# A change to a kernel

A Trainium2 kernel in raw Bass. Each change is traced through the code before it is run; then its result is given, and at the end why.

## The inputs

From the reference program:

~~~python
D_MODEL = 1024
BATCH = 1
SEQ = 1024
DEPTH = 1
PLE_DIM = 256
EPS = 1e-6
GLA_HEADS = 4
GLA_DK = 64
GLA_DV = 128
GLA_RANK = 16
GLA_TAU = 16.0
GLA_CHUNK = 64
GLA_WIDTH = GLA_HEADS * GLA_DV
NSA_HEADS = 8
NSA_KV_HEADS = 2
NSA_GROUP = NSA_HEADS // NSA_KV_HEADS
NSA_DH = 64
NSA_WIDTH = NSA_HEADS * NSA_DH
NSA_KVW = NSA_KV_HEADS * NSA_DH
CMP_LEN = 32
CMP_STRIDE = 16
CMP_HIDDEN = 2 * NSA_DH
SLC_BLOCK = 64
SLC_TOPN = 16
WINDOW = 512
Q_BLOCK = 128
N_BRANCH = 3
ROPE_THETA = 500000.0
ROPE_DIM = NSA_DH // 4
MIX_WIDTH = GLA_WIDTH + NSA_WIDTH
SPLIT_SIZES = [
    GLA_HEADS * GLA_DK,
    GLA_HEADS * GLA_DK,
    GLA_WIDTH,
    GLA_RANK,
    GLA_WIDTH,
    NSA_WIDTH,
    NSA_KVW, NSA_KVW,
    NSA_KVW, NSA_KVW,
    NSA_KVW, NSA_KVW,
    NSA_HEADS * N_BRANCH,
    NSA_WIDTH,
]
IN_WIDTH = int(sum(SPLIT_SIZES))
SPLIT_POINTS = [int(v) for v in np.cumsum(SPLIT_SIZES)[:-1]]
kernel_name = "hymba_gla_nsa_sandwich_ple"
_drawn_inputs = setup_inputs
def setup_inputs(seed: int = 0) -> dict:
    key = jax.random.key(seed)
    ks = jax.random.split(key, 24)
    f32 = jnp.float32
    def nrm(k, shape, scale):
        return jax.random.normal(k, shape, f32) * scale
    def gain(k, shape):
        return 1.0 + 0.01 * jax.random.normal(k, shape, f32)
    L = DEPTH
    return {
        "x": nrm(ks[0], (BATCH, SEQ, D_MODEL), 1.0),
        "p": nrm(ks[1], (DEPTH, BATCH, SEQ, PLE_DIM), 1.0),
        "pre_norm": gain(ks[2], (L, D_MODEL)),
        "w_in": nrm(ks[3], (L, D_MODEL, IN_WIDTH), D_MODEL ** -0.5),
        "gla_a_up": nrm(ks[4], (L, GLA_RANK, GLA_HEADS * GLA_DK), GLA_RANK ** -0.5),
        "gla_a_bias": nrm(ks[5], (L, GLA_HEADS * GLA_DK), 0.1),
        "gla_out_norm": gain(ks[6], (L, GLA_DV)),
        "cmp_pos_k": nrm(ks[7], (L, CMP_LEN, NSA_DH), 0.02),
        "cmp_w1_k": nrm(ks[8], (L, CMP_LEN * NSA_DH, CMP_HIDDEN), (CMP_LEN * NSA_DH) ** -0.5),
        "cmp_w2_k": nrm(ks[9], (L, CMP_HIDDEN, NSA_DH), CMP_HIDDEN ** -0.5),
        "cmp_pos_v": nrm(ks[10], (L, CMP_LEN, NSA_DH), 0.02),
        "cmp_w1_v": nrm(ks[11], (L, CMP_LEN * NSA_DH, CMP_HIDDEN), (CMP_LEN * NSA_DH) ** -0.5),
        "cmp_w2_v": nrm(ks[12], (L, CMP_HIDDEN, NSA_DH), CMP_HIDDEN ** -0.5),
        "w_out": nrm(ks[13], (L, MIX_WIDTH, D_MODEL), MIX_WIDTH ** -0.5),
        "post_norm": gain(ks[14], (L, D_MODEL)),
        "ple_proj": nrm(ks[15], (L, PLE_DIM, D_MODEL), PLE_DIM ** -0.5),
        "ple_gate": nrm(ks[16], (L, D_MODEL, D_MODEL), D_MODEL ** -0.5),
        "ple_norm": gain(ks[17], (L, D_MODEL)),
    }
def setup_inputs(seed=0):
    import zlib
    import numpy as np
    out = dict(_drawn_inputs(seed))
    spreads = {}
    factors = {'pre_norm': 4.432,
     'gla_out_norm': 46.924,
     'cmp_pos_k': 90.107,
     'cmp_pos_v': 157.159,
     'post_norm': 124.55,
     'ple_norm': 200.0,
     'gla_a_bias': 2.776}
    for name, (base, spread) in spreads.items():
        noise = np.random.default_rng([zlib.crc32(name.encode()), seed]).standard_normal(out[name].shape)
        drawn = base * np.exp(spread * noise) if base else spread * noise
        out[name] = __import__('jax').numpy.asarray(drawn.astype(out[name].dtype))
    for name, factor in factors.items():
        out[name] = (out[name] * factor).astype(out[name].dtype)
    return out
~~~

## The kernel

This version passes the check below. Parts that the changes do not touch are left out, as marked.

~~~python
from contextlib import ExitStack
import numpy as np
import concourse.bass as bass
from concourse import mybir
F32 = mybir.dt.float32
F32R = mybir.dt.float32r
BF16 = mybir.dt.bfloat16
U16 = mybir.dt.uint16
# ... lines 9 to 14 stand in the diff
KD = DM // P
EPS = 1e-6
GH, GDK, GDV, RANK = 4, 64, 128, 16
NH, NKV, DH = 8, 2, 64
GRP = NH // NKV
CLEN, CSTR = 32, 16
NCMP = (SEQ - CLEN) // CSTR + 1
CROWS = SEQ // CSTR + NCMP
WINDOW = 512
WT = WINDOW // P + 1
# ... lines 25 to 33 left out
M_WIN, M_CMP = SEQ, SEQ + WT * P
M_END = M_CMP + NCMP + 7 * 8 + 1
def shape_constants():
# ... lines 37 to 53 left out
    low = 0xF14A
# ... lines 55 to 72 left out
def build_program(nc, a):
    chunks = chunk_plan()
    cidx = {c[0]: i for i, c in enumerate(chunks)}
    piece0 = [sum(c[2] for c in chunks[:i]) for i in range(len(chunks) + 1)]
# ... lines 77 to 82 left out
        at = used[0]
        used[0] += int(kb * 1024)
        return at
    def sb(name, shape, dt, at):
        return nc.alloc_sbuf_tensor_at(name, shape, dt, offset=at)
# ... lines 88 to 92 left out
    R6 = region(32)
# ... lines 94 to 116 left out
    def sm(name, shape, dt=F32, size=4):
        n = size
        for s in shape[1:]:
            n *= s
        at = small[0]
        small[0] += (n + 31) // 32 * 32
        assert small[0] <= R8 + int(7.9 * 1024)
        return sb(name, shape, dt, at)
    CT = sm("consts", [P, C_END])
    gpre = sm("pre_gain", [P, KD])
    st = sm("stats", [P, 3, 8])
    st2 = sm("stats_gated", [P, 3, 8])
    GT = sm("gates", [P, NT, NH, 3])
    VC = sm("vc_hi_lo", [P, NKV, P], F32R)
    KCN = sm("kc_tok", [P, NKV, DH])
# ... lines 132 to 137 stand in the diff
    HC = sb("cmp_h", [P, 2, P], F32, R6 + 16384)
    HCT = sb("cmp_hT", [P, 2, 128], F32, R6 + 17408)
    SC = sb("cmp_sig", [P, 2, P], F32, R6 + 18432)
    GAU = sb("gla_a_up", [P, 256], F32, R4 + 20480)
    GGN = sb("gla_gain", [P, GDV], F32, R4 + 21504)
    GBI = sb("gla_bias", [P, 2], F32, R4 + 22016)
    GLS = sb("gla_softplus", [P, 2, SEQ], F32, R6)
# ... lines 145 to 159 left out
    QS = sb("qT_hi_lo", [P, NH, SEQ], F32R, R1)
    K1 = sb("kT_hi_hi", [P, 4, SEQ], F32R, R1 + 32768)
    K2 = sb("kT_lo_lo", [P, 4, SEQ], F32R, R1 + 49152)
    PSL = sb("p_slc", [P, 2, GRP, SEQ], F32, R3)
    PWN = sb("p_win", [P, 2, GRP, WT * P], F32, R4)
# ... lines 165 to 172 stand in the diff
    MGh = sb("mix_glaT_hi", [P, 4, SEQ], F32R, R1)
    MGl = sb("mix_glaT_lo", [P, 4, SEQ], F32R, R1 + 16384)
    MNh = sb("mix_nsaT_hi", [P, 4, SEQ], F32R, R6)
    MNl = sb("mix_nsaT_lo", [P, 4, SEQ], F32R, R6 + 16384)
    H = sb("h_tok", [P, NT, DM], F32, R1 + 32768)
# ... lines 178 to 190 left out
    PSUM = ctx.enter_context(nc.psum_tensor("psum", [P, 8, 512], F32))
    def bank(i):
        return PSUM[:, i, :]
    def sem(name):
        return ctx.enter_context(nc.semaphore(name))
# ... lines 196 to 231 left out
    s_mk = sem("masks_in")
# ... lines 233 to 259 left out
    s_gend = sem("gla_end")
    s_qtr = sem("qk_turned")
    s_qhi = sem("qk_hi")
    s_qlo = sem("qk_lo")
    s_qk = sem("scores")
# ... lines 265 to 270 stand in the diff
    s_pt = sem("probs_turned")
    s_phi = sem("pT_hi_made")
    s_plo = sem("pT_lo_made")
    s_pv = sem("pv_done")
    s_ob = sem("o_half_copied")
# ... lines 276 to 317 left out
    def wait_read(eng, c, b):
        eng.wait_ge(s_eva if reader(c, b) == "A" else s_evd, read_count[c, b])
    def wait_chunk_read(eng, c):
        last = {reader(c, b): b for b in range(chunks[c][3])}
        for b in last.values():
            wait_read(eng, c, b)
# ... lines 324 to 332 left out
    def wait_used(eng, i):
        c, k = piece[i]
        if k < final_piece(c):
            eng.wait_ge(s_wused, used_count[i])
        elif k == chunks[c][2] - 1:
            eng.wait_ge(s_bank, bank0[c + 1])
        else:
            eng.wait_ge(s_bank, bank0[c] + 4)
# ... lines 341 to 356 left out
    EARLY = 4
    TRING, ORING = 2, 2
    steps = [(kv, qt, br) for kv in range(NKV) for qt in qorder[kv] for br in range(3)]
    def span(qt, br):
        if br == 0:
            return 0, NCMP
        n = qt + 1 if br == 1 else min(qt + 1, WT)
        return (qt + 1 - n) * P, n * P
    units = []
    first_unit = []
    for s, (kv, qt, br) in enumerate(steps):
# ... lines 368 to 374 stand in the diff
        + [(kind, h, 1) for hs in ((0, 1), (2, 3)) for kind in "qk" for h in (hs if kind == "q" else (hs[0] // 2, hs[0] // 2 + 2))]
    first_half = 9
    stack_bank = [4, 5, 0, 2, 4, 5, 4, 5, 4] + [1, 3] * 4
    gate_bank = {"nzA": (1, 3, 0, 2), "nzB": (1, 3, 6, 7)}
    def buffer_free(s):
        if s < 6:
            return 0
        late = EARLY <= s // 3 < EARLY + 2 and s % 3 == 1
        return first_unit[s - 5 + late]
    def stacks_needed(step):
        kv, qt, br = step
        if qt >= NT // 2:
            return len(stacks)
        last = [("q", 2 * kv + 1, 0), ("c", 0, 0) if br == 0 else ("k", (br - 1) * NKV + kv, 0)]
        return max(stacks.index(x) for x in last) + 1
    def attention_timeline():
        ops, after = {}, {}
# ... lines 392 to 404 left out
        for u, (kind, _, half) in enumerate(stacks):
            before = [v for v in range(u) if stack_bank[v] == stack_bank[u]]
            ops["stack_turn", u] = "P", {"q": 450, "k": 1130, "c": 450}[kind], 0
            after["stack_turn", u] = [("stack_lo", v) for v in before[-1:]] \
                + [("gate_mm", KD - 1), ("gate_mul", u % 2)] * half
            ops["stack_hi", u] = "A", {"q": 1220, "k": 500, "c": 280}[kind], 0
            after["stack_hi", u] = [("stack_turn", u)]
            ops["stack_lo", u] = "V", {"q": 1420, "k": 600, "c": 280}[kind], 0
# ... lines 413 to 436 stand in the diff
            after["low", u] = [("high", u)]
            ops["values", u] = "P", 430, s
            after["values", u] = [("low", u), ("output", j - ORING), ("gate_mul", 3)]
        for j in range(2 * NT):
            ops["half", j] = "A", 600, 3 * j + 2
# ... lines 442 to 449 stand in the diff
        while len(line) < len(ops):
            best = None
            for rank, kind in enumerate(kinds):
                if not queue[kind]:
                    continue
                op = kind, queue[kind][0]
                deps = [d for d in after[op] if d in ops]
                if any(d not in end for d in deps):
                    continue
                eng, dur, s = ops[op]
# ... lines 460 to 464 left out
            eng, dur, _ = ops[op]
# ... lines 466 to 469 left out
    timeline = attention_timeline()
    scaled = {"V": s_normd, "A": s_norma, "P": s_norm}
    def probs(s):
        kv, qt, br = steps[s]
        if br == 2 and s // 3 < EARLY:
            return PSL[:, (s // 3) % 2, :, 512:1024]
        return (PCM, PSL, PWN)[br][:, (s // 3) % 2]
    def spread(copy, b):
        n, half = divmod(b - 2, 2)
        ps, t0 = bank(b), half * 512
        for kv in range(NKV):
# ... lines 481 to 487 left out
    def _(sp):
# ... lines 489 to 527 left out
        for i in range(piece0[1], piece0[cidx["woA"]]):
# ... lines 529 to 533 left out
            if i == piece0[cidx["nzB"]] + 4:
                sp.wait_ge(s_qtr, 4)
                sp.dma_start(MK[:], a["masks"]).then_inc(s_mk, 16)
# ... lines 537 to 557 left out
    def _(pe):
        pe.wait_ge(s_const, 32)
        for half in range(2):
# ... lines 561 to 569 left out
        def project(name, tokens, ready=None, begin=0):
            c = cidx[name]
            _, moving, kt, banks, _ = chunks[c]
            cuts = [(0, 48), (48, 176), (176, 304)] if name == "ag" else \
                [(m * P, (m + 1) * P) for m in range(4)]
            for k in range(kt):
# ... lines 576 to 578 left out
                kk, col = divmod(k, 2) if name in wide else (k, 0)
                first, final = kk == 0, k >= final_piece(c)
                xh, xl = tokens(kk)
                for b in range(4 * col, 4 * col + 4) if name in wide else range(banks):
# ... lines 583 to 588 left out
                    if moving:
                        lo, hi = cuts[b if name in gate_bank else b // 2]
                        ts = slice(0, 512) if name in gate_bank else slice(b % 2 * 512, b % 2 * 512 + 512)
                        ops = ((wh[:, lo:hi], xh[:, ts]), (wh[:, lo:hi], xl[:, ts]), (wl[:, lo:hi], xh[:, ts]))
                        out = bank(gate_bank[name][b] if name in gate_bank else b)[0:hi - lo, :]
                    else:
                        t = place(c, b)[0] if name in wide else b
                        ts = slice(t * P, t * P + P)
                        ops = ((xh[:, ts], wh), (xh[:, ts], wl), (xl[:, ts], wh))
# ... lines 598 to 724 left out
        def gate_piece(k):
# ... lines 726 to 729 left out
            for b in range(4):
                if k == 0 and b < 2:
                    wait_read(pe, cidx["nzA"], b)
                elif k == 0:
                    pe.wait_ge(s_oge, gate_bank["nzB"][b] + 1)
# ... lines 735 to 742 left out
        def stack_turn(u):
            kind, h, half = stacks[u]
            before = [v for v in range(u) if stack_bank[v] == stack_bank[u]]
            if before:
                pe.wait_ge(s_qlo, before[-1] + 1)
            elif half:
                wait_read(pe, cidx["nzB"], u - first_half)
# ... lines 750 to 753 left out
            for i in range(4):
# ... lines 755 to 758 left out
                elif kind == "k":
                    for r in (slice(0, 64), slice(64, 128)):
                        mm = pe.matmul(bank(stack_bank[u])[r, i * P:(i + 1) * P], KSW[:, t, h], ident,
                                       start=True, stop=True)
            if kind == "c":
                for kv in range(NKV):
                    for r in (slice(0, 64), slice(64, 128)):
# ... lines 766 to 790 stand in the diff
            kv, qt, br = steps[s]
            if i == 0:
                for e in sorted(set(scaler[br])):
                    pe.wait_ge(scaled[e], scaled_count(e, s))
            if u >= TRING:
                pe.wait_ge(s_plo, u - TRING + 1)
            else:
                pe.wait_ge(s_qlo, first_half)
# ... lines 799 to 802 left out
            mm.then_inc(s_pt, 1)
        def values(u):
            s, i = units[u]
            kv, qt, br = steps[s]
            first = br == 0
# ... lines 808 to 811 left out
            elif first:
                wait_read(pe, cidx["nzB"], 2 + j)
            pe.wait_ge(s_plo, u + 1)
            n = NCMP if br == 0 else P
            v = VC[0:n, kv] if br == 0 else VS[:, span(qt, br)[0] // P + i, br - 1, kv]
            pe.matmul(bank(6 + j % ORING), v, PTh[0:n, u % 4], start=first, stop=False)
            pe.matmul(bank(6 + j % ORING), v, PTl[0:n, u % 4], start=False, stop=last).then_inc(s_pv, 1)
# ... lines 819 to 824 stand in the diff
                values(n)
            elif kind == "gate_mm":
                gate_piece(n)
            elif kind == "stack_turn":
                stack_turn(n)
        pe.wait_ge(s_ttr, GRP * len(steps))
        for u in range(8):
            if u == 6:
                pe.wait_ge(s_oev, 2 * NT)
            for i in range(4):
                t = 4 * (u % 2) + i
                mm = pe.transpose(bank(u)[:, i * P:(i + 1) * P], GZ[:, t, (u // 2) * P:(u // 2 + 1) * P], ident)
            mm.then_inc(s_mtr, 1)
        def mixed(k):
# ... lines 839 to 860 left out
        def turned_h(group):
            def tokens(k):
                pe.wait_ge(s_hlo, KD * group + k + 1)
# ... lines 864 to 870 left out
        project("ppA", turned_p, lambda b: pe.wait_ge(s_hlo, KD + b + 1))
# ... lines 872 to 886 left out
    def _(act):
        chain = [0]
        def link(ins):
            chain[0] += 1
            ins.then_inc(s_a, 1)
            act.wait_ge(s_a, chain[0])
# ... lines 893 to 903 left out
        for u in range(2 * KD):
# ... lines 905 to 909 left out
            act.activation(XTh[:, k, half * 512:half * 512 + 512], bank(u % 8), ACT.Copy,
                           scale=gpre[:, k:k + 1]).then_inc(s_xhi, 1)
        def read_out(c, banks=None):
            name = chunks[c][0]
            for b in banks or range(chunks[c][3]):
                ps, done = bank(b), bank0[c] + b + 1
                mine = reader(c, b) == "A"
                out = None
                if name in plain and mine:
                    act.wait_ge(s_bank, done)
                    scale = 1.0
                    if name == "gqk":
                        out = GQK[:, b // 2, b % 2 * 512:b % 2 * 512 + 512]
                        scale = GDK ** -0.5 if b < 4 else 1.0
# ... lines 924 to 970 left out
        def decay_exponents(lev):
# ... lines 972 to 974 left out
            act.activation(halves(x, z, False), halves(x, z, False), ACT.Exp, scale=1.0 / 16).then_inc(s_dec_e, 1)
        def decays_from_start():
            act.wait_ge(s_lv, 10)
            act.activation(XB[1][:], GB[:], ACT.Exp, scale=1.0 / 16).then_inc(s_dec_t, 1)
            act.activation(GBL[:], GB[:].rearrange("p c (t j) -> p c t j", j=P)[:, :, :, P - 1], ACT.Exp,
                           scale=1.0 / 16)
        def decays_to_end():
            act.wait_ge(s_ddk, 1)
            act.activation(XB[2][:], XB[2][:], ACT.Exp, scale=1.0 / 16).then_inc(s_dec_t, 1)
# ... lines 984 to 1036 left out
        def gate_sigmoid(b):
# ... lines 1038 to 1043 left out
            act.activation(SG[:, b % 2], bank(gate_bank["nzB"][b]), ACT.Sigmoid).then_inc(s_sig, 1)
        def stack_hi(u):
            kind, h, half = stacks[u]
            act.wait_ge(s_qtr, u + 1)
            cols, ps = slice(half * 512, half * 512 + 512), bank(stack_bank[u])
# ... lines 1049 to 1051 left out
            elif kind == "k":
                ins = act.activation(K1[:, h, cols], ps, ACT.Copy)
            else:
                ins = act.activation(KC1[:, :, 0:NCMP], ps[:, 0:P].rearrange("p (c j) -> p c j", c=2)[:, :, 0:NCMP],
                                     ACT.Copy)
            ins.then_inc(s_qhi, 1)
        def exponent(n):
# ... lines 1059 to 1067 stand in the diff
            act.wait_ge(s_pt, u + 1)
            if u >= 4:
                act.wait_ge(s_pv, u - 3)
            act.activation(PTh[0:n, u % 4], bank(4 + u % TRING)[0:n], ACT.Copy).then_inc(s_phi, 1)
        def output_half(j):
# ... lines 1073 to 1076 left out
        def scale_act(n):
            s, g = divmod(n, GRP)
            nk = span(*steps[s][1:])[1]
            act.wait_ge(s_rg, s + 1)
            x = probs(s)[:, g, 0:nk]
            act.activation(x, x, ACT.Copy, scale=RG[:, n:n + 1]).then_inc(s_norma, 1)
# ... lines 1083 to 1088 stand in the diff
                tile_hi(n)
            elif kind == "half":
                output_half(n)
            elif kind == "gate_hi":
                split_hi(piece0[cidx["nzB"]] + n)
            elif kind == "gate_sig":
# ... lines 1095 to 1120 left out
        def turn_h(group):
            for k in range(KD):
                act.wait_ge(s_htr, KD * group + k + 1)
# ... lines 1124 to 1146 left out
    def _(pool):
        def inverse_rms(mean_eps, out, total, n, width, done):
            pool.tensor_scalar(mean_eps, total, 1.0 / n, EPS, ALU.mult, ALU.add).then_inc(s_mean, 1)
# ... lines 1150 to 1155 left out
        for group in range(2):
            ts = slice(4 * group, 4 * group + 4)
            pool.wait_ge(s_a, sum(t < ts.stop for t in SUM_ACT))
            pool.wait_ge(s_ssq_d, sum(t < ts.stop for t in SUM_DVE))
            inverse_rms(st[:, 1, ts], st[:, 2, ts], st[:, 0, ts], DM, 4, s_rms)
        def split_lo(i):
            c, k = piece[i]
            w = chunks[c][4]
            pool.wait_ge(s_whi, i + 1)
            pool.tensor_tensor(w_lo(i)[:, 0:w], raw[:, i % RAW, 0:w],
                               w_hi(i)[:, 0:w].bitcast(F32), ALU.subtract).then_inc(s_wlo, 1)
        def decay_keys(lev):
            z, x = LEVELS[lev], XB[lev % 3]
            pool.wait_ge(s_dec_e, lev + 1)
            pool.tensor_tensor(halves(x, z, True), halves(x, z, True), halves(GQK[:, 2:4], z, True),
                               ALU.mult).then_inc(s_dec_x, 1)
        decayed = {("gv", 4): 0, ("gv", 5): 1, ("gv", 6): 2, ("kv3", 4): 3, ("kv3", 5): 4, ("kv3", 6): 5,
                   ("nq", 3): 6}
        for i in range(piece0[cidx["nzB"]] + 2):
            split_lo(i)
            c, k = piece[i]
            if (chunks[c][0], k) in decayed:
                decay_keys(decayed[chunks[c][0], k])
            if chunks[c][0] == "nzA" and k in (5, 7):
                half = (k - 5) // 2
# ... lines 1181 to 1196 stand in the diff
                                                ("pgB", st2, s_ess, 4, s_er)):
                if i == piece0[cidx[name]] + 5:
                    pool.wait_ge(total, n)
                    ts = slice(n - 4, n)
                    inverse_rms(stats[:, 1, ts], stats[:, 2, ts], stats[:, 0, ts], DM, 4, done)
        def last_rms(t):
            ts = slice(4 + t, 5 + t)
            pool.wait_ge(s_tss, t + 1)
            inverse_rms(st2[:, 1, ts], st2[:, 2, ts], st2[:, 0, ts], DM, 1, s_tr)
        def add_last(t, half, cols):
            pool.wait_ge(s_to, t + half + 1)
            pool.wait_ge(s_oh, 16 * 4)
            pool.dma_start(a["out"][0, (4 + t) * P:(5 + t) * P, cols], normed(t)[:, cols],
                           accum_op=ALU.add).then_inc(s_acc, 16)
# ... lines 1211 to 1217 left out
        for half in range(2):
            add_last(3, half, slice(512 * half, 512 * half + 512))
    @block.vector
    def _(dve):
        chain = [0]
        def link(ins):
            chain[0] += 1
            ins.then_inc(s_d, 1)
            dve.wait_ge(s_d, chain[0])
        dve.wait_ge(s_const, 32)
        def sum_squares(n):
# ... lines 1229 to 1232 left out
            dve.tensor_tensor_reduce(GV[:, 0:2].rearrange("p a b -> p (a b)"), XN[:, t], XN[:, t], 1.0, 0.0,
                                     ALU.mult, ALU.add, st[:, 0, t:t + 1]).then_inc(s_ssq_d, 1)
        def scale_x(group):
            dve.wait_ge(s_rms, group + 1)
            for t in range(4 * group, 4 * group + 4):
                dve.wait_ge(s_x[t], 16)
                dve.tensor_scalar(XN[:, t], XN[:, t], st[:, 2, t:t + 1], None, ALU.mult).then_inc(s_xn, 1)
# ... lines 1240 to 1243 left out
        for u in range(2 * KD):
# ... lines 1245 to 1249 left out
            dve.scalar_tensor_tensor(XTl[:, k, cols], bank(u % 8), gpre[:, k:k + 1],
                                     XTh[:, k, cols].bitcast(F32), ALU.mult, ALU.subtract).then_inc(s_xlo, 1)
        def read_out(c):
            name = chunks[c][0]
            for b in range(chunks[c][3]):
                ps, done = bank(b), bank0[c] + b + 1
# ... lines 1256 to 1258 left out
                if name in plain:
                    dve.wait_ge(s_bank, done)
                    if name == "gqk":
                        out = GQK[:, b // 2, b % 2 * 512:b % 2 * 512 + 512]
                        if b < 4:
                            dve.tensor_scalar(out, ps, GDK ** -0.5, None, ALU.mult).then_inc(s_evd, 1)
# ... lines 1265 to 1272 left out
                    dve.tensor_copy(out, ps).then_inc(s_evd, 1)
                elif name == "kv3":
                    dve.wait_ge(s_vhi, b + 1)
                    v = ps.rearrange("p (r w c) -> p r w c", r=2, w=2)[:, :, 1]
                    dve.tensor_tensor(VS[:, b, :, :, DH:P], v.rearrange("p r (c d) -> p r c d", c=2),
                                      VS[:, b, :, :, 0:DH].bitcast(F32), ALU.subtract).then_inc(s_evd, 1)
# ... lines 1279 to 1281 left out
                elif name in ("gz", "nzA"):
                    dve.wait_ge(s_sig, b + 1 + (8 if name == "nzA" else 0))
                    out = GZ[:, b] if name == "gz" else NZ[:, b, 0:512]
                    dve.tensor_tensor(out, bank(gate_bank[name][b]) if name in gate_bank else ps, SG[:, b % 2],
                                      ALU.mult).then_inc(s_evd, 1)
# ... lines 1287 to 1360 left out
        one = CT[:, C_ONE:C_ONE + 1].to_broadcast([P, P])
# ... lines 1362 to 1369 left out
        for n in range(2):
            ins = dve.tensor_tensor(HC[0:CROWS, n], bank(6 + n)[0:CROWS, 0:P], SC[0:CROWS, n], ALU.mult)
# ... lines 1372 to 1386 left out
        for t in range(NT):
            ins = dve.tensor_tensor(ATT[:, t], ident.unsqueeze(1).to_broadcast([P, GH, P]),
# ... lines 1389 to 1406 left out
        dve.tensor_tensor(XB[2][:].rearrange("p c (t j) -> p (c t) j", j=P),
                          b3[:, :, P - 1:P].to_broadcast([P, 2 * NT, P]), b3, ALU.subtract).then_inc(s_ddk, 1)
# ... lines 1409 to 1412 left out
        dve.tensor_tensor(GQK[:, 0:2], GQK[:, 0:2], XB[1][:], ALU.mult).then_inc(s_qdec, 1)
        dve.wait_ge(s_dec_t, 2)
        dve.wait_ge(s_dec_x, 7)
        dve.tensor_tensor(GQK[:, 2:4], GQK[:, 2:4], XB[2][:], ALU.mult).then_inc(s_kdec, 1)
# ... lines 1417 to 1423 left out
        for t in range(NT - 1):
# ... lines 1425 to 1427 left out
            for ct in range(2):
                for par in range(2):
                    r, cols = slice(64 * par, 64 * par + 64), slice(par * P, (par + 1) * P)
                    new, add = state(t + 1)[r, ct, cols], bank(t)[r, ct * 256 + par * P:ct * 256 + (par + 1) * P]
                    if t == 0:
                        ins = dve.tensor_copy(new, add)
                    else:
                        ins = dve.scalar_tensor_tensor(new, state(t)[r, ct, cols], GBL[r, ct, t:t + 1], add,
# ... lines 1436 to 1440 left out
        for t in range(NT):
            wait_read(dve, cidx["gz"], t)
            z = GZ[:, t].rearrange("p (h d) -> p h d", h=GH)
            dve.tensor_tensor(z, z, GGN[:].unsqueeze(1).to_broadcast([P, GH, GDV]), ALU.mult).then_inc(s_gain, 1)
        def gate_gla(half):
            for t in range(4 * half, 4 * half + 4):
                dve.wait_ge(s_orms, half + 1)
                dve.wait_ge(s_gain, t + 1)
                for h in range(GH):
                    hs = slice(h * P, (h + 1) * P)
                    i = t * GH + h
                    ins = dve.scalar_tensor_tensor(GZ[:, t, hs], GV[:, t, hs], GSS[:, 2, i:i + 1], GZ[:, t, hs],
                                                   ALU.mult, ALU.mult)
                ins.then_inc(s_gend, 1)
# ... lines 1455 to 1457 left out
        def gate_mul(b):
            dve.wait_ge(s_sig, 8 + 4 + b + 1)
            dve.tensor_tensor(NZ[:, b, 512:1024], bank(gate_bank["nzB"][b]), SG[:, b % 2], ALU.mult).then_inc(s_evd, 1)
        def stack_lo(u):
            kind, h, half = stacks[u]
            dve.wait_ge(s_qhi, u + 1)
            cols, ps = slice(half * 512, half * 512 + 512), bank(stack_bank[u])
            if kind == "q":
                for par in range(2):
                    ins = dve.tensor_tensor(QS[64:128, 2 * h + par, cols], ps[64 * par:64 * par + 64],
                                            QS[0:64, 2 * h + par, cols].bitcast(F32), ALU.subtract)
            elif kind == "k":
                ins = dve.tensor_tensor(K2[:, h, cols], ps, K1[:, h, cols].bitcast(F32), ALU.subtract)
            else:
                for kc in (KC1, KC2):
                    dve.memset(kc[:, :, NCMP:NCMP + 1].bitcast(F32), 0.0)
                ins = dve.tensor_tensor(KC2[:, :, 0:NCMP],
# ... lines 1475 to 1504 stand in the diff
            dve.wait_ge(s_rg, s + 1)
            x = probs(s)[:, g, 0:nk]
            dve.tensor_scalar(x, x, RG[:, n:n + 1], None, ALU.mult).then_inc(s_normd, 1)
        def tile_lo(u):
            s, i = units[u]
            n = min(P, span(*steps[s][1:])[1])
            dve.wait_ge(s_phi, u + 1)
            dve.tensor_tensor(PTl[0:n, u % 4], bank(4 + u % TRING)[0:n], PTh[0:n, u % 4].bitcast(F32),
                              ALU.subtract).then_inc(s_plo, 1)
        def output_tile(j):
            kv, qt, _ = steps[3 * j]
# ... lines 1516 to 1518 left out
            for par in range(2):
                ins = dve.tensor_tensor(OT[64 * par:64 * par + 64], o[:, :, par], ob[:, :, par], ALU.add)
            ins.then_inc(s_oev, 1)
            dve.wait_ge(s_oev, j + 1)
            if j == 0:
                wait_read(dve, cidx["nzB"], 3)
            z = NZ[:, 2 * kv:2 * kv + 2, qt * P:(qt + 1) * P]
            dve.tensor_tensor(z, z, OT[:], ALU.mult).then_inc(s_nend, 1)
# ... lines 1527 to 1532 stand in the diff
                scale_dve(n)
            elif kind == "low":
                tile_lo(n)
            elif kind == "output":
                output_tile(n)
            elif kind == "gate_mul":
# ... lines 1539 to 1541 left out
        for u in range(8):
            cols = slice(u % 2 * 512, u % 2 * 512 + 512)
            dve.wait_ge(s_mhi, u + 1)
            dve.tensor_tensor(MGl[:, u // 2, cols], bank(u), MGh[:, u // 2, cols].bitcast(F32),
                              ALU.subtract).then_inc(s_mlo, 1)
        for m in range(4):
            dve.wait_ge(s_nhi, m + 1)
            dve.tensor_tensor(MNl[:, m], NZ[:, m], MNh[:, m].bitcast(F32), ALU.subtract).then_inc(s_nlo, 1)
        def add_normed(x, t, stats, gain, done):
            link(dve.scalar_tensor_tensor(TMP[:, t % 3], x[:, t], stats[:, 2, t:t + 1], gain[:],
                                          ALU.mult, ALU.mult))
            dve.tensor_tensor(H[:, t], H[:, t], TMP[:, t % 3], ALU.add).then_inc(done, 1)
# ... lines 1554 to 1557 left out
        def turn_h(group):
            for k in range(KD):
                cols = slice(group * 512, group * 512 + 512)
                dve.wait_ge(s_hhi, KD * group + k + 1)
                dve.tensor_tensor(HTl[:, k, cols], bank(k), HTh[:, k, cols].bitcast(F32),
                                  ALU.subtract).then_inc(s_hlo, 1)
        read_out(cidx["woA"])
        for u in range(4):
            cols = slice(u % 2 * 512, u % 2 * 512 + 512)
            dve.wait_ge(s_pphi, u + 1)
            dve.tensor_tensor(pTl[:, u // 2, cols], bank(4 + u), pTh[:, u // 2, cols].bitcast(F32),
                              ALU.subtract).then_inc(s_pplo, 1)
# ... lines 1570 to 1580 left out
        def last_e(t, half):
# ... lines 1582 to 1584 left out
            dve.tensor_tensor(g, bank(4 * half + t), g, ALU.mult).then_inc(s_te, 1)
        def last_out(t):
            dve.wait_ge(s_tr, t + 1)
            for half in range(2 if t == 3 else 1):
                cols = slice(512 * half, 512 * half + 512) if t == 3 else slice(0, DM)
                dve.scalar_tensor_tensor(normed(t)[:, cols], GATE[:, 4 + t, cols], st2[:, 2, 4 + t:5 + t],
                                         GPL[:, cols], ALU.mult, ALU.mult).then_inc(s_to, 1)
# ... lines 1592 to 1618 left out
~~~

## The check

Each version is built for the chip and then run in the instruction-level simulator with its race detector on. The run must end, and the outputs must be finite and agree with the reference within bounds. A version can fail by a data race, a semaphore race, a deadlock, NaN or inf, wrong values, a read of memory that it has not written, or a refusal by the build. The simulator fills memory that was never written with NaN and refuses most reads of bytes that still belong to an earlier tile.

## Change 1, to the kernel above

~~~diff
--- before.py
+++ after.py
@@ -9,6 +9,7 @@
 U32 = mybir.dt.uint32
 ALU = mybir.AluOpType
 ACT = mybir.ActivationFunctionType
+FREE = mybir.AxisListType.X
 P = 128
 SEQ, DM = 1024, 1024
 NT = SEQ // P
@@ -132,6 +133,7 @@
     NM = sm("neg_max", [P, 4 * 48])
     SU = sm("exp_sum", [P, 4 * 48])
     RG = sm("gate_over_sum", [P, 4 * 48])
+    CMX = sm("cmp_max", [P, 2, GRP])
     ident = CT[:, C_ID:C_ID + P]
     W2 = sm("cmp_w2", [P, 2, DH])
     PB = sm("cmp_pos", [P, 2, 16])
@@ -165,8 +167,8 @@
     PCM = sb("p_cmp", [P, 2, GRP, 64], F32, R4 + 20480)
     PTh = sb("pT_hi", [P, 4, 512], F32R, R2)
     PTl = sb("pT_lo", [P, 4, 512], F32R, R2 + 8192)
-    KC1 = sb("kcT_hi_hi", [P, NKV, 64], F32R, R6 + 7168)
-    KC2 = sb("kcT_lo_lo", [P, NKV, 64], F32R, R6 + 7680)
+    KC = sb("kcT_hi_lo", [P, NKV, 2, 64], F32R, R6 + 7168)
+    KC1, KC2 = KC[:, :, 0], KC[:, :, 1]
     MK = sb("masks", [P, M_END], U16, R6)
     OB = sb("o_low_half", [64, 512], F32, R6 + 4096)
     OT = sb("o_sum", [P, 2, P], F32, R6 + 6144)
@@ -265,6 +267,14 @@
     s_ttr = sem("scores_masked")
     s_exp = sem("probs")
     s_rg = sem("gate_over_sum")
+    s_rcp = sem("sum_inverted")
+    s_cqk = sem("cmp_scores")
+    s_csum = sem("cmp_scores_summed")
+    s_cmask = sem("cmp_scores_masked")
+    s_cmax = sem("cmp_max_made")
+    s_csub = sem("cmp_max_taken")
+    s_cexp = sem("cmp_probs")
+    s_cadd = sem("cmp_probs_summed")
     s_norm = sem("probs_scaled")
     s_normd = sem("probs_scaled_dve")
     s_norma = sem("probs_scaled_act")
@@ -368,7 +378,25 @@
         first_unit.append(len(units))
         units += [(s, i) for i in range(-(-span(qt, br)[1] // P))]
     first_unit.append(len(units))
-    scaler = ("PPPP", "VPAP", "VPAP")
+    scaler = ("P", "APAP", "VPAP")
+    events, event_of = [], {}
+    for s_, (kv_, qt_, br_) in enumerate(steps):
+        for g_ in range(GRP if br_ else 1):
+            event_of[s_, g_] = len(events)
+            events.append((s_, g_))
+    def masked_count(s, g):
+        return sum(1 for t, h in events[:event_of[s, g] + 1] if steps[t][2])
+    def compressed_count(s):
+        return s // 3 + 1
+    def bank_pair(s, g):
+        return event_of[s, g] % 2 * 2
+    def pair_freed(s, g):
+        return events[event_of[s, g] - 2] if event_of[s, g] >= 2 else None
+    def scores_at(s, g):
+        nk = span(*steps[s][1:])[1]
+        first = 128 if nk == 640 else 0
+        b = bank_pair(s, g)
+        return PSUM[:, b:b + 2].rearrange("p a b -> p (a b)")[:, first:first + nk], 512 - first
     def scaled_count(e, s):
         return sum(scaler[br].count(e) for _, _, br in steps[:s + 1])
     stacks = [("q", h, 0) for h in range(4)] + [("c", 0, 0)] + [("k", h, 0) for h in (0, 2, 1, 3)] \
@@ -413,24 +441,39 @@
             after["stack_lo", u] = [("stack_hi", u)]
         for s, step in enumerate(steps):
             nk = span(*step[1:])[1]
+            freed = pair_freed(s, 0)
+            after_pair = lambda f: [] if f is None else [("mask_max", GRP * f[0] + f[1]) if steps[f[0]][2] else ("csum", f[0])]
+            reuse = ("turn", buffer_free(s) - 1)
+            if step[2] == 0:
+                ops["cscore", s] = "P", 500, s
+                after["cscore", s] = after_pair(freed) + [("stack_lo", stacks_needed(step) - 1)]
+                for kind, eng, dur, *deps in (("csum", "V", 450, ("cscore", s), reuse), ("cmask", "G", 950, ("csum", s)),
+                                              ("cmax", "V", 400, ("cmask", s)), ("csub", "G", 950, ("cmax", s)),
+                                              ("cexp", "A", 550, ("csub", s)), ("gate", "V", 600, ("cexp", s)),
+                                              ("gates", "G", 400, ("gate", s)), ("cscale", "G", 950, ("gates", s))):
+                    ops[kind, s] = eng, dur, s
+                    after[kind, s] = deps
+                continue
             for g in range(GRP):
                 n = GRP * s + g
-                ops["score", n] = "P", 0.83 * nk + 60, s
-                after["score", n] = [("mask_max", n - 2), ("stack_lo", stacks_needed(step) - 1)]
+                ops["score", n] = "P", 0.9 * nk + 60, s
+                after["score", n] = after_pair(pair_freed(s, g)) + [("stack_lo", stacks_needed(step) - 1)]
                 ops["mask_max", n] = "V", 1.04 * nk + 120, s
-                after["mask_max", n] = [("score", n), ("turn", buffer_free(s) - 1)]
+                after["mask_max", n] = [("score", n), reuse]
                 ops["exponent", n] = "A", 0.83 * nk + 250, s
                 after["exponent", n] = [("mask_max", n)]
                 e = scaler[step[2]][g]
-                ops["scale" + e, n] = e if e != "P" else "G", {"V": 0.6, "A": 0.83, "P": 3.6}[e] * nk + 150, s
-                after["scale" + e, n] = [("gate", s)]
-            ops["gate", s] = "V", 250, s
+                ops["scale" + e, n] = e if e != "P" else "G", {"V": 0.6, "A": 0.83, "P": 3.0}[e] * nk + 150, s
+                after["scale" + e, n] = [("gates", s)]
+            ops["gate", s] = "V", 180, s
             after["gate", s] = [("exponent", GRP * s + GRP - 1)]
+            ops["gates", s] = "G", 400, s
+            after["gates", s] = [("gate", s)]
         for u, (s, i) in enumerate(units):
             j = s // 3
             ops["turn", u] = "P", 430, s
-            after["turn", u] = [("scale" + scaler[steps[s][2]][g], GRP * s + g) for g in range(GRP)] \
-                + [("low", u - TRING), ("gate_mm", KD - 1), ("stack_lo", first_half - 1)]
+            after["turn", u] = ([("scale" + scaler[steps[s][2]][g], GRP * s + g) for g in range(GRP)]
+                                if steps[s][2] else [("cscale", s)]) + [("low", u - TRING), ("gate_mm", KD - 1), ("stack_lo", first_half - 1)]
             ops["high", u] = "A", 600, s
             after["high", u] = [("turn", u), ("values", u - 4)]
             ops["low", u] = "V", 720, s
@@ -442,8 +485,8 @@
             after["half", j] = [("values", first_unit[3 * j + 3] - 1), ("output", j - 1)]
             ops["output", j] = "V", 900, 3 * j + 2
             after["output", j] = [("half", j)]
-        kinds = ["values", "half", "output", "low", "high", "turn", "gate", "scaleV", "scaleA", "scaleP",
-                 "exponent", "mask_max", "score", "gate_mul", "gate_sig", "stack_lo", "stack_hi", "stack_turn",
+        kinds = ["values", "half", "output", "low", "high", "turn", "gate", "gates", "cmax", "cexp", "csub", "cmask", "cscale", "scaleV", "scaleA", "scaleP",
+                 "exponent", "csum", "mask_max", "cscore", "score", "gate_mul", "gate_sig", "stack_lo", "stack_hi", "stack_turn",
                  "gate_lo", "gate_hi", "gate_mm"]
         queue = {k: sorted(n for kind, n in ops if kind == k) for k in kinds}
         free, end, line = {"P": 0, "V": 7000, "A": 3000, "G": 0}, {}, []
@@ -766,25 +809,35 @@
                         mm = pe.matmul(bank(stack_bank[u])[r, kv * 64:kv * 64 + NCMP], KCN[0:NCMP, kv],
                                        ident[0:NCMP, 0:NCMP], start=True, stop=True)
             mm.then_inc(s_qtr, 1)
+        def wait_pair(s, g):
+            freed = pair_freed(s, g)
+            if freed and steps[freed[0]][2]:
+                pe.wait_ge(s_ttr, masked_count(*freed))
+            elif freed:
+                pe.wait_ge(s_csum, compressed_count(freed[0]))
+        def compressed_scores(s):
+            kv, qt, _ = steps[s]
+            wait_pair(s, 0)
+            pe.wait_ge(s_qlo, stacks_needed(steps[s]))
+            for g in range(GRP):
+                mm = pe.matmul(bank(bank_pair(s, 0))[:, g * P:(g + 1) * P], QS[:, kv * GRP + g, qt * P:(qt + 1) * P],
+                               KC[:, kv].rearrange("p a j -> p (a j)"), start=True, stop=True)
+            mm.then_inc(s_cqk, 1)
         def scores(n):
             s, g = divmod(n, GRP)
             kv, qt, br = steps[s]
             k0, nk = span(qt, br)
-            if n >= 2:
-                pe.wait_ge(s_ttr, n - 1)
+            wait_pair(s, g)
             if g == 0:
                 pe.wait_ge(s_qlo, stacks_needed(steps[s]))
             lhs = QS[:, kv * GRP + g, qt * P:(qt + 1) * P]
-            for c0 in range(0, nk, 512):
-                w = min(512, nk - c0) if br else NCMP + 1
-                out = bank(n % 2 * 2 + c0 // 512)[:, 0:w]
-                if br == 0:
-                    kk = [KC1[:, kv], KC2[:, kv]]
-                else:
-                    ks = slice(k0 + c0, k0 + c0 + w)
-                    kk = [K1[:, (br - 1) * NKV + kv, ks], K2[:, (br - 1) * NKV + kv, ks]]
-                pe.matmul(out, lhs, kk[0], start=True, stop=False)
-                mm = pe.matmul(out, lhs, kk[1], start=False, stop=True)
+            out, cut = scores_at(s, g)
+            for c0, c1 in ((0, min(cut, nk)), (cut, nk)):
+                if c0 < c1:
+                    ks = slice(k0 + c0, k0 + c1)
+                    h = (br - 1) * NKV + kv
+                    pe.matmul(out[:, c0:c1], lhs, K1[:, h, ks], start=True, stop=False)
+                    mm = pe.matmul(out[:, c0:c1], lhs, K2[:, h, ks], start=False, stop=True)
             mm.then_inc(s_qk, 1)
         def turn(u):
             s, i = units[u]
@@ -819,6 +872,8 @@
         for kind, n in timeline:
             if kind == "score":
                 scores(n)
+            elif kind == "cscore":
+                compressed_scores(n)
             elif kind == "turn":
                 turn(n)
             elif kind == "values":
@@ -1059,9 +1114,13 @@
             s, g = divmod(n, GRP)
             kv, qt, br = steps[s]
             nk = span(qt, br)[1]
-            act.wait_ge(s_ttr, n + 1)
+            act.wait_ge(s_ttr, masked_count(s, g))
             act.activation(probs(s)[:, g, 0:nk], probs(s)[:, g, 0:nk], ACT.Exp, bias=NM[:, n:n + 1],
                            scale=-1.0, accum_out=SU[:, n:n + 1]).then_inc(s_exp, 1)
+        def compressed_exponent(s):
+            act.wait_ge(s_csub, compressed_count(s))
+            x = probs(s)[:, :, 0:NCMP]
+            act.activation(x, x, ACT.Exp, scale=DH ** -0.5).then_inc(s_cexp, 1)
         def tile_hi(u):
             s, i = units[u]
             n = min(P, span(*steps[s][1:])[1])
@@ -1083,6 +1142,8 @@
         for kind, n in timeline:
             if kind == "exponent":
                 exponent(n)
+            elif kind == "cexp":
+                compressed_exponent(n)
             elif kind == "scaleA":
                 scale_act(n)
             elif kind == "high":
@@ -1181,16 +1242,46 @@
                 pool.wait_ge(s_og, 4 * half + 4)
                 ts = slice(4 * GH * half, 4 * GH * half + 4 * GH)
                 inverse_rms(GSS[:, 1, ts], GSS[:, 2, ts], GSS[:, 0, ts], GDV, 4 * GH, s_orms)
-        for kind, n in timeline:
-            if kind == "gate_lo":
-                split_lo(piece0[cidx["nzB"]] + n)
-            if kind != "scaleP":
-                continue
+        def compressed_mask(s):
+            qt = steps[s][1]
+            x, m0 = probs(s)[:, :, 0:NCMP], M_CMP + 7 * 8 - 8 * qt
+            pool.wait_ge(s_csum, compressed_count(s))
+            pool.tensor_tensor(x, x, MK[:, m0:m0 + NCMP].bitcast(BF16).unsqueeze(1).to_broadcast([P, GRP, NCMP]),
+                               ALU.add).then_inc(s_cmask, 1)
+        def compressed_less_max(s):
+            x = probs(s)[:, :, 0:NCMP]
+            pool.wait_ge(s_cmax, compressed_count(s))
+            pool.tensor_tensor(x, x, CMX[:, (s // 3) % 2].unsqueeze(2).to_broadcast([P, GRP, NCMP]),
+                               ALU.subtract).then_inc(s_csub, 1)
+        def gates(s):
+            kv, qt, br = steps[s]
+            n = slice(GRP * s, GRP * s + GRP)
+            pool.wait_ge(s_rcp, s + 1)
+            pool.tensor_tensor(RG[:, n], RG[:, n], GT[:, qt, kv * GRP:(kv + 1) * GRP, br], ALU.mult).then_inc(s_rg, 1)
+        def compressed_scale(s):
+            x = probs(s)[:, :, 0:NCMP]
+            pool.wait_ge(s_rg, s + 1)
+            pool.tensor_tensor(x, x, RG[:, GRP * s:GRP * s + GRP].unsqueeze(2).to_broadcast([P, GRP, NCMP]),
+                               ALU.mult).then_inc(s_norm, 1)
+        def scale_pool(n):
             s, g = divmod(n, GRP)
             nk = span(*steps[s][1:])[1]
             pool.wait_ge(s_rg, s + 1)
             pool.tensor_scalar(probs(s)[:, g, 0:nk], probs(s)[:, g, 0:nk], RG[:, n:n + 1], None,
                                ALU.mult).then_inc(s_norm, 1)
+        for kind, n in timeline:
+            if kind == "gate_lo":
+                split_lo(piece0[cidx["nzB"]] + n)
+            elif kind == "cmask":
+                compressed_mask(n)
+            elif kind == "csub":
+                compressed_less_max(n)
+            elif kind == "gates":
+                gates(n)
+            elif kind == "cscale":
+                compressed_scale(n)
+            elif kind == "scaleP":
+                scale_pool(n)
         for i in range(piece0[cidx["woA"]], len(piece)):
             split_lo(i)
             for name, stats, total, n, done in (("woB", st, s_hss, 4, s_hr), ("pgA", st, s_hss, 8, s_hr),
@@ -1475,30 +1566,46 @@
                                         ps[:, 0:P].rearrange("p (c j) -> p c j", c=2)[:, :, 0:NCMP],
                                         KC1[:, :, 0:NCMP].bitcast(F32), ALU.subtract)
             ins.then_inc(s_qlo, 1)
+        def ready_buffer(s):
+            if s < 2:
+                dve.wait_ge(s_mk, 16)
+                dve.wait_ge(s_gend, NT)
+            if s == 3 * EARLY:
+                wait_read(dve, cidx["nzB"], 3)
+            if s >= 6:
+                dve.wait_ge(s_pt, buffer_free(s))
+        def compressed_sum(s):
+            ready_buffer(s)
+            dve.wait_ge(s_cqk, compressed_count(s))
+            v = bank(bank_pair(s, 0)).rearrange("p (g a j) -> p g a j", g=GRP, a=2)
+            dve.tensor_tensor(probs(s)[:, :, 0:NCMP], v[:, :, 0, 0:NCMP], v[:, :, 1, 0:NCMP],
+                              ALU.add).then_inc(s_csum, 1)
+        def compressed_max(s):
+            if s >= 6:
+                dve.wait_ge(s_csub, compressed_count(s) - 2)
+            dve.wait_ge(s_cmask, compressed_count(s))
+            dve.tensor_reduce(CMX[:, (s // 3) % 2], probs(s)[:, :, 0:NCMP], FREE, ALU.max).then_inc(s_cmax, 1)
         def mask_max(n):
             s, g = divmod(n, GRP)
             kv, qt, br = steps[s]
             nk = span(qt, br)[1]
-            m0 = {0: M_CMP + 7 * 8 - 8 * qt, 1: SEQ - nk, 2: M_WIN + WT * P - nk}[br]
-            dve.wait_ge(s_qk, n + 1)
-            if n == 0:
-                dve.wait_ge(s_mk, 16)
-                dve.wait_ge(s_gend, NT)
-            if g == 0 and s == 3 * EARLY:
-                wait_read(dve, cidx["nzB"], 3)
-            if g == 0 and s >= 6:
-                dve.wait_ge(s_pt, buffer_free(s))
-            ps = PSUM[:, n % 2 * 2:n % 2 * 2 + 2].rearrange("p a b -> p (a b)")[:, 0:nk]
-            dve.tensor_tensor_reduce(probs(s)[:, g, 0:nk], ps, MK[:, m0:m0 + nk].bitcast(BF16),
+            m0 = {1: SEQ - nk, 2: M_WIN + WT * P - nk}[br]
+            if g == 0:
+                ready_buffer(s)
+            dve.wait_ge(s_qk, masked_count(s, g))
+            dve.tensor_tensor_reduce(probs(s)[:, g, 0:nk], scores_at(s, g)[0], MK[:, m0:m0 + nk].bitcast(BF16),
                                      -(DH ** -0.5), 3.0e38, ALU.add, ALU.min,
                                      NM[:, n:n + 1]).then_inc(s_ttr, 1)
         def gate_over_sum(s):
             kv, qt, br = steps[s]
             n = slice(GRP * s, GRP * s + GRP)
-            dve.wait_ge(s_exp, GRP * (s + 1))
-            link(dve.reciprocal(RG[:, n], SU[:, n]))
-            dve.tensor_tensor(RG[:, n], RG[:, n], GT[:, qt, kv * GRP:(kv + 1) * GRP, br],
-                              ALU.mult).then_inc(s_rg, 1)
+            if br == 0:
+                dve.wait_ge(s_cexp, compressed_count(s))
+                dve.tensor_reduce(SU[:, n], probs(s)[:, :, 0:NCMP], FREE, ALU.add).then_inc(s_cadd, 1)
+                dve.wait_ge(s_cadd, compressed_count(s))
+            else:
+                dve.wait_ge(s_exp, masked_count(s, GRP - 1))
+            dve.reciprocal(RG[:, n], SU[:, n]).then_inc(s_rcp, 1)
         def scale_dve(n):
             s, g = divmod(n, GRP)
             nk = span(*steps[s][1:])[1]
@@ -1527,6 +1634,10 @@
         for kind, n in timeline:
             if kind == "mask_max":
                 mask_max(n)
+            elif kind == "csum":
+                compressed_sum(n)
+            elif kind == "cmax":
+                compressed_max(n)
             elif kind == "gate":
                 gate_over_sum(n)
             elif kind == "scaleV":
~~~

### Trace

**Step 1: the diff in order.**
- `FREE` is added as a reduction axis name.
- `CMX` is added, [P, 2, 4] F32, 32 bytes in the small region.
- `KC1` and `KC2` become views of one `KC` at R6+7168, [P, 2, 2, 64].
- Eight semaphores are added: `s_rcp`, `s_cqk`, `s_csum`, `s_cmask`, `s_cmax`, `s_csub`, `s_cexp`, `s_cadd`.
- `scaler` becomes `("P", "APAP", "VPAP")`. Helpers `events`, `masked_count`, `bank_pair`, `pair_freed` and `scores_at` arrive.
- The timeline gives branch 0 its own chain (`cscore` to `cscale`) and adds `gates` on Pool.
- PE: `compressed_scores` is added, and `scores` is limited to branches 1 and 2 with a new cut.
- ACT: `exponent` waits on `masked_count`, and `compressed_exponent` is added.
- Pool: mask, max subtraction, gates and the compressed scale are added.
- DVE: `compressed_sum` and `compressed_max` are added, `mask_max` loses branch 0, and `gate_over_sum` keeps the reciprocal, loses the gate multiply and gains the sum for branch 0.
- Dispatch lines are added on all four engines.

**Step 2: KC layout.** The old pair was [P, 2, 64] F32R each, 512 bytes at 7168 and 512 at 7680. The new `KC` is 2·2·64·4 = 1024 bytes at 7168, ending at 8192, the same span. Column 63 of both halves is zeroed by `for kc in (KC1, KC2)` with the memset of `NCMP:NCMP + 1`. The moving operand `KC[:, kv]` is 128 columns, all written before `s_qlo` covers stack 4. `stacks_needed` includes ("c", 0, 0) for branch 0. The matmul reads only written bytes.

**Step 3: compressed scores in PSUM.** Four matmuls write columns 0-127, 128-255, 256-383 and 384-511 of one bank, each with `start=True, stop=True`. A later first-matmul clear removes bits and leaves data, by the Trainium skill's PSUM page, and no group accumulates across another. The data survives. Each matmul contracts 128 rows of `QS` (hi and lo halves) against the duplicated key rows, so the sum of the hi part and the lo part is the full product.

**Step 4: bank pairs.** Events are numbered (0,0)=0, then (1,0..3)=1..4, (2,0..3)=5..8, (3,0)=9. Event 0 has pair 0, event 1 pair 2, event 2 pair 0. Event 2 waits for `s_csum` ≥ 1, since its freed event is branch 0. Event 3 frees event 1 and waits `s_ttr` ≥ 1. Event 9 frees event 7 = (2,2), where `masked_count` = 7. Event 11 frees 9 and waits `s_csum` ≥ 2. The last event is 16·9−1 = 143, and its freed event 141 gives a masked count of 126. Even if the two PE kinds are issued out of step order, the chain per pair holds.

**Step 5: the cut.** For nk = 640, `first` = 128 and `cut` = 384: columns 128-511 of the first bank, then 256 columns of the second. For nk = 1024, `first` = 0 and `cut` = 512. For nk = 128, `min(512, 128)` gives one piece and the second has c0 = 512 > 128, so it is skipped. Every output stays in one bank.

**Step 6: compressed_sum operands.** The instruction takes `v[:, :, 0, 0:NCMP]` and `v[:, :, 1, 0:NCMP]`, and `v` is a view of `bank(bank_pair(s, 0))`. Both tensor inputs are in PSUM. The Trainium skill's PSUM page says a VectorE instruction may take at most one tensor input from PSUM, and that the chip reads a second as zeros without an error. On the chip the low key part would vanish. Whether the builder refuses this, or whether the simulator models the zeros, the printed lines do not show. It is a real fault of legality and a possible refusal.

**Step 7: Pool and reduction operands.** `compressed_mask`, `compressed_less_max`, `gates` and `compressed_scale` use `probs`, `MK`, `CMX`, `RG` and `GT`, all SBUF. The mask DMA is reached transitively: `ready_buffer` waits `s_mk` for s < 2, before the `s_csum` that Pool awaits. `CMX` slots alternate by (s // 3) % 2, and for s ≥ 6 the `s_csub` wait of count−2 protects reuse.

**Step 8: softmax chain.** csum, Pool mask, max, subtract, then Exp with scale 1/8 of (x − max): correct. Each link has its own count s // 3 + 1. The sum is ordered before the reciprocal by `s_cadd`. `gates` waits `s_rcp` ≥ s+1, and DVE issues `gate` in sorted step order, so the count names the step. The multiply increments `s_rg`, as its readers expect.

**Step 9: s_norm order.** Could `cscale` of step 3 run on Pool before the second `scaleP` of step 2? Its only dependency is `("gates", s)`, and its rank is ahead of `scaleP`. If that happened, PE's turn for step 2, waiting for 1 + 2 + 2 = 5 on `s_norm`, could pass with group 3 unscaled. The choice rule in lines 460 to 464 is left out, so this remains a possible race.

**Step 10: every remaining user of s_ttr.** The only printed increment is in `mask_max`, and `ops["mask_max", n]` is now created only past the `continue`, for branches 1 and 2. There are 2·8·3 = 48 steps, of which 32 have br ≠ 0, so `s_ttr` ends at 32·4 = 128. Before the change all 48 steps gave 192. The waits in `wait_pair` and `exponent` were moved to `masked_count`, at most 128.

One wait was not. After the PE timeline stands `pe.wait_ge(s_ttr, GRP * len(steps))`, between the hunks at 819 and 1059 and in neither. It asks for 4·48 = 192. The new branch-0 work signals `s_csum`, not `s_ttr`.

**Step 11: consequence.** PE finishes its timeline and stops at 192 with the semaphore at 128. The eight transposes of `GZ` that increment `s_mtr` are never issued. DVE then waits for `s_mhi`, whose source is a copy of those banks, and the output projections never run. No printed line supplies the missing 64.

**Step 12: other users.** `s_qk` counts only masked scores and is awaited with `masked_count(s, g)`: consistent. `scaled_count("P", s)` counts one for branch 0, matching a single `s_norm` increment. `s_exp` is awaited with `masked_count(s, GRP - 1)`, also consistent.

**Step 13: weighing.** The stale wait of 192 against 128 is certain on every schedule once the kernel builds. The two-PSUM operand could draw a refusal earlier, and the Pool order could draw a race report earlier, but both depend on unseen behaviour. Wrong values would come later, since the run cannot end. The forecast is a hang of PE at the wait after the attention timeline.

Verdict before the run: it deadlocks (chance of passing: 2 in 100).

### Result

The version was refused by the build.

~~~text
AssertionError: tensor_tensor: in0 and in1 cannot both be in PSUM; an instruction reads at most one non-scalar input from PSUM (copy one to SBUF first)
  line 1727, in kernel: build_program(nc, aps)
  line 1311, in build_program: @block.vector
  line 1638, in _: compressed_sum(n)
  line 1581, in compressed_sum: dve.tensor_tensor(probs(s)[:, :, 0:NCMP], v[:, :, 0, 0:NCMP], v[:, :, 1, 0:NCMP],
~~~

## Trying a fix

Step 6 found this fault: `in0` and `in1` at line 1581 are the two `v` slices of one PSUM bank. A `tensor_reduce` over `a` adds them through one PSUM input. Step 10's stale `s_ttr` wait, 192 against 128, is mended too with `masked_count`.

~~~diff
--- before.py
+++ after.py
@@ -883,5 +883,5 @@
             elif kind == "stack_turn":
                 stack_turn(n)
-        pe.wait_ge(s_ttr, GRP * len(steps))
+        pe.wait_ge(s_ttr, masked_count(len(steps) - 1, GRP - 1))
         for u in range(8):
             if u == 6:
@@ -1578,7 +1578,6 @@
             ready_buffer(s)
             dve.wait_ge(s_cqk, compressed_count(s))
-            v = bank(bank_pair(s, 0)).rearrange("p (g a j) -> p g a j", g=GRP, a=2)
-            dve.tensor_tensor(probs(s)[:, :, 0:NCMP], v[:, :, 0, 0:NCMP], v[:, :, 1, 0:NCMP],
-                              ALU.add).then_inc(s_csum, 1)
+            v = bank(bank_pair(s, 0)).rearrange("p (g a j) -> p g j a", g=GRP, a=2)
+            dve.tensor_reduce(probs(s)[:, :, 0:NCMP], v[:, :, 0:NCMP], FREE, ALU.add).then_inc(s_csum, 1)
         def compressed_max(s):
             if s >= 6:
~~~

The reduction takes one PSUM tensor with three free dimensions, 4, 63 and 2, and adds the same pair for each key, so `s_csum` keeps its meaning. PE's last wait becomes 128, which `mask_max` supplies. The new risk is that the builder dislikes the permuted view. The `s_norm` order between `cscale` and an earlier `scaleP`, set by lines left out, may still show as a race. A pass is more likely than not. Chance of passing: 73 in 100.

The patched version passed the check.

The run confirms that the two hunks together pass, and tests neither alone; the patched version was not run on a chip. The patch cures the fault: the reduction reads one PSUM tensor and still adds both products for each key. The change to 128 only corrects a stale count. No order is added, and no part of the change is given up. The `s_norm` order was only raised as a possible risk, resting on left-out lines, and no race showed.

## Why change 1 failed

The rule is one non-scalar PSUM input for each VectorE instruction; the build asserts it, and the Trainium skill's PSUM page states it for the chip. Before the change the two key parts were added by accumulating matmuls, with `start=False` on the second, and `mask_max` read one PSUM tensor beside `MK` in SBUF.

The second fault, which no run showed, follows another rule: a wait may not ask for more increments than its semaphore receives. Before the change every step raised `s_ttr` four times, so `GRP * len(steps)` was the exact total.

On a chip. The build refuses this version, so no program exists and nothing reaches a chip.

The trace in hindsight. Step 6 found the refused instruction and the rule, but left open "Whether the builder refuses this". Step 13 then ranked the stale wait first because it is "certain on every schedule once the kernel builds". That condition was the weak point: an illegal operand pair is met during the build, before any wait can run. Both inputs are cut from `bank(...)`, which was enough to rank a refusal ahead of a deadlock.

Steps 10 and 11 are sound on the count: 32 steps of 4 give 128 against 192. The hang itself was not run.

Step 9 left a race open. The guard that PE's `turn` has on Pool's scaling is only a count, and `"P"`, `"APAP"` and `"VPAP"` do give 1 + 2 + 2 = 5. The order rests on selection lines that are left out. The patched version keeps the timeline of the failing one, and no race was reported in its run.

To carry over. When a change splits a PSUM result and recombines it with a two-input VectorE instruction, check which memory each input is in; a breach of the one-PSUM-input rule should be ranked ahead of any hang, since the builder can refuse it before anything runs.
